# A change to a kernel

A Trainium2 kernel in raw Bass. Each change is traced through the code before it is run; then its result is given, and at the end why.

## The inputs

From the reference program:

~~~python
D_MODEL = 1024
BATCH = 1
SEQ = 1024
DEPTH = 1
HEAD_DIM = 64
FOX_HEADS = 8
SWA_HEADS = 8
SWA_KV_HEADS = 2
SWA_GROUP = SWA_HEADS // SWA_KV_HEADS
FOX_W = FOX_HEADS * HEAD_DIM
SWA_QW = SWA_HEADS * HEAD_DIM
SWA_KVW = SWA_KV_HEADS * HEAD_DIM
MIX_WIDTH = FOX_W + SWA_QW
WINDOW = 128
Q_BLOCK = 128
ROPE_THETA = 10000.0
OFF_FQ = 0
OFF_FK = OFF_FQ + FOX_W
OFF_FV = OFF_FK + FOX_W
OFF_FF = OFF_FV + FOX_W
OFF_SQ = OFF_FF + FOX_HEADS
OFF_SK = OFF_SQ + SWA_QW
OFF_SV = OFF_SK + SWA_KVW
IN_COLS = OFF_SV + SWA_KVW
PEER_HEADS = 8
N_KEYS = 128
N_EXPERTS = N_KEYS * N_KEYS
PEER_DKEY = 256
PEER_HALF = PEER_DKEY // 2
PEER_TOPK = 16
PEER_TOK_BLOCK = 128
LN_EPS = 1e-5
ALPHA = (2.0 * DEPTH) ** 0.25
BETA = (8.0 * DEPTH) ** -0.25
kernel_name = "hymba_fox_swa_sink_peer_deepnorm"
_drawn_inputs = setup_inputs
def setup_inputs(seed: int = 0) -> dict:
    key = jax.random.key(seed)
    ks = jax.random.split(key, 14)
    f32 = jnp.float32
    nrm = lambda k, shape: jax.random.normal(k, shape, dtype=f32)
    x = nrm(ks[0], (BATCH, SEQ, D_MODEL))
    w_in = nrm(ks[1], (DEPTH, D_MODEL, IN_COLS)) * D_MODEL ** -0.5
    b_forget = 0.1 * nrm(ks[2], (DEPTH, FOX_HEADS))
    swa_sinks = 0.1 * nrm(ks[3], (DEPTH, SWA_HEADS))
    w_out = nrm(ks[4], (DEPTH, MIX_WIDTH, D_MODEL)) * MIX_WIDTH ** -0.5 * BETA
    ln1_g = 1.0 + 0.01 * nrm(ks[5], (DEPTH, D_MODEL))
    ln1_b = 0.01 * nrm(ks[6], (DEPTH, D_MODEL))
    w_query = nrm(ks[7], (DEPTH, D_MODEL, PEER_HEADS * PEER_DKEY)) * D_MODEL ** -0.5
    sub_keys = nrm(ks[8], (DEPTH, PEER_HEADS, 2, N_KEYS, PEER_HALF)) * PEER_HALF ** -0.5
    expert_u = nrm(ks[9], (DEPTH, N_EXPERTS, D_MODEL)) * D_MODEL ** -0.5
    expert_v = nrm(ks[10], (DEPTH, N_EXPERTS, D_MODEL)) * BETA
    ln2_g = 1.0 + 0.01 * nrm(ks[11], (DEPTH, D_MODEL))
    ln2_b = 0.01 * nrm(ks[12], (DEPTH, D_MODEL))
    return {"x": x, "w_in": w_in, "b_forget": b_forget, "swa_sinks": swa_sinks, "w_out": w_out,
            "ln1_g": ln1_g, "ln1_b": ln1_b, "w_query": w_query, "sub_keys": sub_keys,
            "expert_u": expert_u, "expert_v": expert_v, "ln2_g": ln2_g, "ln2_b": ln2_b}
def setup_inputs(seed=0):
    import zlib
    import numpy as np
    out = dict(_drawn_inputs(seed))
    spreads = {}
    factors = {'swa_sinks': 51.754, 'ln2_g': 32.004, 'ln2_b': 32.65}
    for name, (base, spread) in spreads.items():
        noise = np.random.default_rng([zlib.crc32(name.encode()), seed]).standard_normal(out[name].shape)
        drawn = base * np.exp(spread * noise) if base else spread * noise
        out[name] = __import__('jax').numpy.asarray(drawn.astype(out[name].dtype))
    for name, factor in factors.items():
        out[name] = (out[name] * factor).astype(out[name].dtype)
    return out
~~~

## The kernel

This version passes the check below. Parts that the changes do not touch are left out, as marked.

~~~python
from contextlib import ExitStack
from dataclasses import dataclass
import numpy as np
import concourse.bass as bass
from concourse import mybir
P = 128
D_MODEL = 1024
SEQ = 1024
KD = D_MODEL // P
TILES = SEQ // P
HEAD_DIM = 64
FOX_HEADS = 8
SWA_HEADS = 8
PAIRS = FOX_HEADS // 2
N_KEYS = 128
PEER_HEADS = 8
TOPK = 16
# ... lines 18 to 20 left out
GATHERED = 3
# ... lines 22 to 26 left out
PICKS = SHARE * GATHERED
TAKES = 2 * TURNS * PICKS
RING = 6
LN_EPS = 1e-5
ALPHA = 2.0 ** 0.25
SCALE = HEAD_DIM ** -0.5
# ... lines 33 to 41 left out
HALVES = ((0, (DENSE + 1) // 2), ((DENSE + 1) // 2, DENSE // 2))
# ... lines 43 to 63 left out
PROBS = 4
# ... lines 65 to 86 left out
def newton_rstd(dve, moments, std, rstd, tmp, moments_done, n_moments, std_done, n_std, step, n):
# ... lines 88 to 90 left out
    dve.tensor_scalar(tmp, moments[:, 1:2], LN_EPS, -0.5, ALU.add, ALU.mult).then_inc(step, 1)
    dve.wait_ge(step, n + 2)
    dve.scalar_tensor_tensor(tmp, tmp, rstd, rstd, ALU.mult, ALU.mult).then_inc(step, 1)
# ... lines 94 to 96 left out
    dve.tensor_tensor(rstd, rstd, tmp, ALU.mult).then_inc(step, 1)
    dve.wait_ge(step, n + 5)
@dataclass
class LocalAttention:
    q_t: list
    sk_t: object
    sv_rows: object
# ... lines 104 to 106 left out
def attention_phase(nc, x_t, w_fox, w_swa, w_skv, w_forget, b_forget, sinks, w_out, consts, mixed_t, neg_c_rows, wide,
                    early, x1_t, ident, iota, local):
    with ExitStack() as ctx:
        sb = lambda name, shape, dt=F32: ctx.enter_context(nc.sbuf_tensor("att_" + name, shape, dt))
        sem = lambda name: ctx.enter_context(nc.semaphore(name))
        xt = wide.rearrange("p c n -> p (c n)").bitcast(BF16).rearrange("p (h c n) -> p h c n", h=2, c=KD)
        flat = lambda at, size: early[:, at:at + size]
        w_raw = flat(0, 3 * KD * P).rearrange("p (j c n) -> p j c n", j=3, c=KD)
        at = 3 * KD * P
        w_pair = flat(at, 6 * KD * P).bitcast(BF16).rearrange("p (k h j c n) -> p k h j c n", k=2, h=2, j=3, c=KD)
        w_o_raw = [flat(at + D_MODEL * c, D_MODEL) for c in range(6)] + [flat(D_MODEL * c, D_MODEL) for c in (1, 2)]
        at += 6 * KD * P
        w_sq = flat(at, 2 * KD * P).bitcast(BF16).rearrange("p (k h c n) -> p k h c n", k=2, h=2, c=KD)
        at += 2 * KD * P
        probs = flat(at, PROBS * SEQ).rearrange("p (k n) -> p k n", k=PROBS)
        raw = flat(at + PROBS * SEQ, SEQ)
# ... lines 123 to 135 left out
        sk_t, sv_rows = local.sk_t, local.sv_rows
        rope_tmp = sb("rope_tmp", [P, SEQ])
        probs_t = sb("probs_t", [P, 2, SEQ])
        neg_max = sb("neg_max", [P, PROBS, 2])
        row_sum = sb("row_sum", [P, PROBS, 2])
# ... lines 141 to 143 left out
        w_kv_raw = probs[:, 0:2].rearrange("p j (c n) -> p j c n", c=KD)
        w_k = (probs[:, 2].bitcast(BF16).rearrange("p (h c n) -> p h c n", h=2, c=KD))
# ... lines 146 to 150 left out
        zeros = probs_t[0:FOX_HEADS, 0]
        s_psum = [ctx.enter_context(nc.psum_tensor(f"s_psum{k}", [P, 2, 512], F32)) for k in range(2)]
        t_psum = [ctx.enter_context(nc.psum_tensor(f"t_psum{k}", [P, 512], F32)) for k in range(2)]
        o_psum = ctx.enter_context(nc.psum_tensor("a_o_psum", [P, P], F32))
        p_psum = ctx.enter_context(nc.psum_tensor("p_psum", [P, 512], F32))
# ... lines 156 to 170 left out
        exp_done, turned, turn_copied = sem("exp_done"), sem("turned"), sem("turn_copied")
        inv_done, normed, pv_done = sem("inv_done"), sem("normed"), sem("pv_done")
        out_hi, out_copied = sem("out_hi"), sem("out_copied")
# ... lines 174 to 176 left out
        with nc.Block() as block:
            @block.sync
            def _(sp):
# ... lines 180 to 183 left out
                for group, (first, count) in enumerate(X_GROUPS[1:], 1):
                    for c in range(first, first + count):
# ... lines 186 to 189 left out
                sp.dma_start(ident[:, :], consts["ident"]).then_inc(const_in, 16)
# ... lines 191 to 197 left out
                def store(pair):
                    sp.wait_ge(out_copied, TILES * (pair + 1))
# ... lines 200 to 203 left out
                def swap(pair):
                    for half in range(2):
                        part = slice(half * 512, half * 512 + 512)
# ... lines 207 to 240 left out
            def _(pe):
# ... lines 242 to 245 left out
                def project_fox(pair, kp, first, last):
                    for piece in range(first, last):
# ... lines 248 to 264 left out
                def project_swa(pair, kp, first, last):
                    for piece in range(first, last):
# ... lines 267 to 299 left out
                for t in range(TILES):
                    mm = pe.transpose(s_psum[1][0:FOX_HEADS, t // 4, t % 4 * P:t % 4 * P + P], f_rows[:, t], ident)
# ... lines 302 to 305 left out
                for t in range(TILES):
                    mm = pe.transpose(t_psum[0][:, t * FOX_HEADS:(t + 1) * FOX_HEADS], c_row[:, t * P:(t + 1) * P],
                                      ident[0:FOX_HEADS, 0:FOX_HEADS])
                mm.then_inc(first_made, 1)
                def scores(pair, kp, u):
# ... lines 311 to 316 left out
                    for half in range((length + 511) // 512):
                        n = min(512, length - half * 512)
                        for hh in range(2):
                            rows = slice(HEAD_DIM * hh, HEAD_DIM * hh + HEAD_DIM)
# ... lines 321 to 326 left out
                def turn(pair, u):
                    qb, n = query_block(pair, u), UNITS * pair + u
                    pe.wait_ge(normed, n + 1)
                    if past(n):
                        pe.wait_ge(turn_copied, n)
                    for b in range(qb + 1):
                        mm = pe.transpose(t_psum[b // 4][:, b % 4 * P:b % 4 * P + P],
                                          probs[:, u % PROBS, b * P:(b + 1) * P], ident[:, :])
                    mm.then_inc(turned, 1)
                def values(pair, kp, m):
# ... lines 337 to 340 left out
                    if past(n):
                        pe.wait_ge(out_copied, n)
                    for b in range(qb + 1):
                        for hh in range(2):
                            dims = slice(HEAD_DIM * hh, HEAD_DIM * hh + HEAD_DIM)
                            mm = pe.matmul(o_psum[dims, :], v_rows[kp][:, b, dims],
                                           probs_t[:, hh, b * P:(b + 1) * P], start=(b == 0), stop=(b == qb))
                    mm.then_inc(pv_done, 1)
                def project(pair, kp, last, first, end):
                    if last:
                        for piece in range(first, end):
                            pair = piece // (2 * KD)
                            project_swa(pair, pair % 2, piece % (2 * KD), piece % (2 * KD) + 1)
                    else:
                        project_fox(pair + 1, 1 - kp, first, end)
# ... lines 356 to 378 left out
            def _(dve):
                for c in range(KD):
                    dve.wait_ge(x_hi, c + 1)
                    dve.tensor_tensor(xt[:, 1, c], x_raw[:, c], xt[:, 0, c], ALU.subtract).then_inc(x_lo, 1)
                    if c == 0:
                        dve.wait_ge(w_hi, 1)
                        dve.tensor_tensor(w_k[:, 1], w_kv_raw[:, 0], w_k[:, 0], ALU.subtract).then_inc(w_lo, 1)
                dve.wait_ge(w_hi, 3)
                dve.tensor_tensor(w_vf[:, 1, :, 0:P], w_kv_raw[:, 1], w_vf[:, 0, :, 0:P], ALU.subtract
                                  ).then_inc(w_lo, 1)
                dve.tensor_tensor(w_vf[:, 1, :, P:VF], w_f_raw[:, :, :], w_vf[:, 0, :, P:VF], ALU.subtract
                                  ).then_inc(w_lo, 1)
                dve.wait_ge(const_in, 16 * 8)
                dve.tensor_copy(ident16[:, :], ident[:, :]).then_inc(const_made, 1)
                dve.tensor_copy(masks16[:, :], masks[:, :]).then_inc(const_made, 1)
                dve.tensor_scalar(neg_sink[:, :, :], sink[:, :, :], -1.0, None, ALU.mult).then_inc(const_made, 1)
                dve.memset(zeros, 0.0).then_inc(const_made, 1)
                dve.wait_ge(first_copied, 1)
                dve.tensor_tensor(sk_t[:, :], raw[:, :], cos[:, :], ALU.mult).then_inc(rope_step, 1)
# ... lines 398 to 400 left out
                dve.tensor_scalar(f_tmp, f_flat, -1.0, None, ALU.mult).then_inc(f_step, 1)
# ... lines 402 to 405 left out
                dve.tensor_tensor(rope_tmp[:, :], s_flat[1], sin[:, :], ALU.mult).then_inc(rope_step, 1)
# ... lines 407 to 409 left out
                dve.tensor_tensor(f_flat, f_tmp, f_flat, ALU.subtract).then_inc(f_step, 1)
# ... lines 411 to 414 left out
                def copy_out(pair, kp, m):
# ... lines 416 to 419 left out
                    cols = slice(qb * P, (qb + 1) * P)
                    dve.tensor_copy(pair_out[:, kp, 0, cols], o_psum[:, :]).then_inc(out_hi, 1)
                    dve.wait_ge(out_hi, TILES * pair + m + 1)
                    dve.tensor_tensor(pair_out[:, kp, 1, cols], o_psum[:, :], pair_out[:, kp, 0, cols], ALU.subtract
                                      ).then_inc(out_copied, 1)
                def rope(pair, half):
                    n = 2 * pair + half
                    part = slice(half * 512, half * 512 + 512)
                    dve.wait_ge(chunk_copied, FOX_CHUNKS * PAIRS + SWA_CHUNKS * pair + half + 1)
                    dve.tensor_tensor(local.q_t[pair][:, part], raw[:, part], cos[:, part], ALU.mult).then_inc(rope_step, 1)
                    dve.wait_ge(shifted_in[half], 64 * (pair + 1))
                    dve.tensor_tensor(rope_tmp[:, part], rope_tmp[:, part], sin[:, part], ALU.mult).then_inc(rope_step, 1)
# ... lines 432 to 434 left out
                def bias_and_max(pair, u):
# ... lines 436 to 443 left out
                    dve.scalar_tensor_tensor(
                        probs[:, u % PROBS, 0:length],
# ... lines 446 to 449 left out
                    dve.tensor_reduce(neg_max[:, u % PROBS, 0:1], probs[:, u % PROBS, 0:length], AX.X, ALU.max,
                                      negate=True).then_inc(max_done, 1)
                def w_o_low(c):
                    dve.wait_ge(w_o_hi, c + 1)
                    dve.tensor_tensor(xt[:, 1, c], w_o_raw[c], xt[:, 0, c], ALU.subtract).then_inc(w_o_lo, 1)
                def normalise(pair, u):
                    n, length = UNITS * pair + u, (query_block(pair, u) + 1) * P
                    dve.wait_ge(exp_done, n + 1)
                    dve.reciprocal(row_sum[:, u % PROBS, 0:1], row_sum[:, u % PROBS, 0:1]).then_inc(inv_done, 1)
                    dve.wait_ge(inv_done, n + 1)
                    dve.tensor_scalar(probs[:, u % PROBS, 0:length], probs[:, u % PROBS, 0:length],
                                      row_sum[:, u % PROBS, 0:1], None, ALU.mult).then_inc(normed, 1)
                def normalise_ahead(pair, u, last):
                    if u + 1 < UNITS:
                        normalise(pair, u + 1)
                    elif not last:
                        normalise(pair + 1, 0)
# ... lines 467 to 496 left out
                normalise(0, 0)
# ... lines 498 to 500 left out
            def _(pool):
                for n in range(2 * PAIRS):
# ... lines 503 to 514 left out
                    pool.tensor_tensor(split[:, 1], raw_w, split[:, 0], ALU.subtract).then_inc(pair_lo, 1)
                pool.wait_ge(rope_step, 6 * PAIRS + 2)
                for c in range(OUT_LOW_BY_POOL):
                    pool.wait_ge(w_o_hi, c + 1)
                    pool.tensor_tensor(xt[:, 1, c], w_o_raw[c], xt[:, 0, c], ALU.subtract).then_inc(w_o_lo, 1)
            @block.scalar
            def _(act):
                def copy_chunk(pair, kp, chunk):
                    act.wait_ge(chunk_done, FOX_CHUNKS * pair + chunk + 1)
                    bank, half = chunk_bank(pair, chunk), chunk % 2
                    part = slice(half * 512, half * 512 + 512)
# ... lines 526 to 533 left out
                def copy_raw(pair, half):
# ... lines 535 to 537 left out
                    part = slice(half * 512, half * 512 + 512)
                    act.activation(raw[:, part], p_psum[:, :], ACT.Copy, scale=SCALE).then_inc(chunk_copied, 1)
                for c in range(KD):
                    for group, (first, count) in enumerate(X_GROUPS):
                        if c == first:
# ... lines 543 to 553 left out
                for k, bank in enumerate(vf_psum):
                    tiles = slice(VF_TILES * k, min(VF_TILES * (k + 1), TILES))
                    act.activation(f_rows[:, tiles], bank[:, 0:tiles.stop - tiles.start, P:VF], ACT.Copy
                                   ).then_inc(first_copied, 1)
                for k, bank in enumerate(vf_psum):
                    tiles = slice(VF_TILES * k, min(VF_TILES * (k + 1), TILES))
                    act.activation(sv_rows[:, tiles], bank[:, 0:tiles.stop - tiles.start, 0:P], ACT.Copy
# ... lines 561 to 570 left out
                def exponentials(pair, u):
                    length = (query_block(pair, u) + 1) * P
                    act.wait_ge(max_done, UNITS * pair + u + 1)
                    act.activation(probs[:, u % PROBS, 0:length], probs[:, u % PROBS, 0:length], ACT.Exp,
                                   bias=neg_max[:, u % PROBS, 0:1], accum_out=row_sum[:, u % PROBS, 0:1]
                                   ).then_inc(exp_done, 1)
                def copy_turned(pair, u):
# ... lines 578 to 582 left out
                    for bank in range((blocks + 3) // 4):
                        width = min(4, blocks - 4 * bank) * P
                        cp = act.activation(probs_t[:, u % 2, bank * 512:bank * 512 + width],
                                            t_psum[bank][:, 0:width], ACT.Copy)
# ... lines 587 to 606 left out
                    attend(pair, pair % 2, last=pair == PAIRS - 1)
def mix_phase(nc, mixed_t, x_rows, ln1_g, ln1_b, w_query, sub_keys, x1_rows, x1_split, wide, early, x1_t, ident,
              keys, local, g_psum, q_done):
    units = TILES * PAIRS
    with ExitStack() as ctx:
        sb = lambda name, shape, dt=F32: ctx.enter_context(nc.sbuf_tensor("mx_" + name, shape, dt))
        sem = lambda name: ctx.enter_context(nc.semaphore("mx_" + name))
        w_q = early.rearrange("p (s c n) -> p s c n", s=SETS, c=KD)
        w_o = wide.rearrange("p c n -> p (c n)").bitcast(BF16).rearrange("p (h c n) -> p h c n", h=2, c=KD)
        sq_t, sk_t, sv_rows = local.q_t, local.sk_t, local.sv_rows
        ident16, masks16, neg_sink = local.ident16, local.masks16, local.neg_sink
        mixed = sb("mixed", [P, 2, 2, PAIRS, P], BF16)
        near = sb("near", [P, 2, 2, PAIRS, P], BF16)
        rows = sb("rows", [P, 2, D_MODEL])
        split = sb("split", [P, 2, 2, KD, P], BF16)
# ... lines 622 to 642 stand in the diff
        x1_t_ready, hi_ready, lo_ready = sem("x1_t_ready"), sem("hi_ready"), sem("lo_ready")
        x1_stored = [sem(f"x1_stored{k}") for k in range(2)]
        split_stored = [sem(f"split_stored{k}") for k in range(2)]
        def window(n):
            t = n // PAIRS
            first = P * max(t - 1, 0)
            return t, n % PAIRS, first, (t + 1) * P - first
        MIX = PAIRS // 2
        NORM, TURN, STEPS = MIX + PAIRS, MIX + 2 * PAIRS - 1, units + PAIRS + 1
        with nc.Block() as block:
            @block.sync
            def _(sp):
                def load_mixed(t):
                    sp.dma_start(mixed[:, t % 2], mixed_t[t]).then_inc(mixed_in[t % 2], 16)
                def load_rows(t):
# ... lines 658 to 681 left out
                    sp.wait_ge(x1_stored[k], 16 * (TILES // 2))
                    sp.wait_ge(split_stored[k], 16 * (TILES // 2))
                sp.wait_ge(keys_in, 16 * (TILES - 4 + 1))
            @block.tensor
            def _(pe):
                def score(n):
                    t, j, first, width = window(n)
                    if n > 0:
                        pe.wait_ge(exp_done, n)
                    for g in range(2):
                        rows_of = slice(HEAD_DIM * g, HEAD_DIM * g + HEAD_DIM)
                        pe.matmul(g_psum[:, g, 0:width], sq_t[j][rows_of, t * P:(t + 1) * P],
                                  sk_t[rows_of, first:first + width], start=True, stop=True)
                    for g in range(2):
                        mm = pe.matmul(g_psum[:, g, 0:width], ident16, masks16[:, 2 * P - width:2 * P],
# ... lines 697 to 703 stand in the diff
                        if n < PAIRS and b % 2:
                            continue
                        mm = pe.transpose(t_psum[:, b * P:(b + 1) * P], probs[:, n % 2, b * P:(b + 1) * P], ident)
                    mm.then_inc(probs_turned, 1)
                def values(n):
                    t, j, first, width = window(n)
# ... lines 710 to 725 stand in the diff
                        if t >= 2:
                            pe.wait_ge(hi_ready, t - 1)
                    if c >= PAIRS:
                        pe.wait_ge(out_copied, PAIRS * t + c - PAIRS + 1)
                    for a, b in ((0, 0), (0, 1), (1, 0)):
                        left = mixed[:, t % 2, a, c] if c < PAIRS else near[:, t % 2, a, c - PAIRS]
                        for half in range(2):
                            mm = pe.matmul(acc[t % 2][:, half * 512:half * 512 + 512], left,
                                           w_o[:, b, c, half * 512:half * 512 + 512],
                                           start=(c == 0 and a + b == 0), stop=(c == KD - 1 and a == 1))
                    if c == KD - 1:
                        mm.then_inc(mix_done, 1)
                def turn_x1(t):
                    pe.wait_ge(x1_done, t + 1)
                    for c in range(KD):
                        mm = pe.transpose(acc[t % 2][:, c * P:(c + 1) * P], rows[:, t % 2, c * P:(c + 1) * P], ident)
                    mm.then_inc(turned, 1)
                def first_queries(first, last):
                    pe.wait_ge(sets_in, 16 * 4)
                    pe.wait_ge(x1_t_ready, DENSE + 1)
                    for unit in range(first, last):
                        for c in range(KD):
                            mm = pe.matmul(g_psum[:, unit // 4, unit % 4 * P:unit % 4 * P + P], w_q[:, unit, c],
                                           x1_t[:, c, DENSE * P:(DENSE + 1) * P],
                                           start=(c == 0), stop=(c == KD - 1))
                        if unit % 4 == 3:
                            mm.then_inc(q_done, 1)
                score(0)
                for n in range(STEPS):
# ... lines 755 to 762 stand in the diff
                        turn_x1((n - TURN) // PAIRS)
                    if 0 <= mixed_tile < TILES:
                        mix(mixed_tile, c)
                    if n < units:
                        values(n)
                    if 0 <= mixed_tile < TILES:
                        mix(mixed_tile, c + 1)
                first_queries(0, 4)
                turn_x1(TILES - 1)
                first_queries(4, 8)
            @block.vector
# ... lines 774 to 785 stand in the diff
                    dve.wait_ge(scored, n + 1)
                    dve.tensor_reduce(neg_max[:, k], g_psum[:, :, 0:width], AX.X, ALU.max, negate=True
                                      ).then_inc(max_step, 1)
                    dve.wait_ge(max_step, n + 1)
# ... lines 790 to 808 stand in the diff
                        dve.wait_ge(rows_in[t % 2], 16 * (t // 2 + 1))
                        dve.wait_ge(mix_done, t + 1)
                        dve.scalar_tensor_tensor(row, row, ALPHA, acc[t % 2][:, :], ALU.mult, ALU.add
                                                 ).then_inc(summed, 1)
                        dve.wait_ge(summed, t + 1)
                        dve.bn_stats(stats[:, 0], row[:, 0:512])
                        dve.bn_stats(stats[:, 1], row[:, 512:1024]).then_inc(stats_done, 1)
                        dve.wait_ge(stats_done, t + 1)
                        dve.nop(nofuse=True)
                        dve.bn_aggr(moments[:, :], stats[:, :, :]).then_inc(moments_done, 1)
                    elif stage_no == 1:
                        newton_rstd(dve, moments[:, :], std[:, :], rstd[:, :], newton[:, :],
                                    moments_done, t + 1, std_done, t + 1, rstd_step, 5 * t)
                    else:
                        if t == 0:
                            dve.wait_ge(ln_in, 32)
                        dve.scalar_tensor_tensor(row, row, moments[:, 0:1], ln_g[:, :], ALU.subtract, ALU.mult
                                                 ).then_inc(centred, 1)
                        dve.wait_ge(centred, t + 1)
# ... lines 828 to 842 stand in the diff
                    width = window(n)[3]
                    act.wait_ge(probs_turned, n + 1)
                    if n > 0:
                        act.wait_ge(values_done, n)
                    act.activation(probs_t[:, :].rearrange("p (g n) -> p g n", g=2)[:, :, 0:width],
                                   t_psum[:, :].rearrange("p (g n) -> p g n", g=2)[:, :, 0:width],
                                   ACT.Copy).then_inc(turn_copied, 1)
                def exponentials(n):
                    width, k = window(n)[3], n % 2
                    act.wait_ge(gap_made, n + 1)
                    if n >= 2:
                        act.wait_ge(probs_turned, n - 1)
                    for g in range(2):
                        act.activation(probs[:, k, g * 256:g * 256 + width], g_psum[:, g, 0:width],
                                       ACT.Exp, bias=neg_max[:, k, g:g + 1], accum_out=row_sum[:, k, g:g + 1])
                    act.activation(sink_exp[:, k], sink_exp[:, k], ACT.Exp).then_inc(exp_done, 1)
# ... lines 859 to 877 left out
                for n in range(STEPS):
                    if n < units:
# ... lines 880 to 882 left out
                    if n + 1 < units:
# ... lines 884 to 888 left out
            def _(pool):
                for t in range(TILES):
                    pool.wait_ge(x1_t_ready, t + 1)
                    pool.wait_ge(hi_ready, t + 1)
                    pool.tensor_tensor(split[:, t % 2, 1], x1_t[:, :, t * P:(t + 1) * P], split[:, t % 2, 0],
                                       ALU.subtract).then_inc(lo_ready, 1)
def routing_phase(nc, gates, gates_late, pick_index, pick_gate, wide, early, x1_t, ident, iota, keys, gates_psum, q_done,
                  load_early, stage_stored, fetch_early, h_psum, xs_in, u_in, u_hi_done, u_lo_done, h_done, load_third_u,
                  u_blocks, h_early, pre_stored):
    with ExitStack() as ctx:
        sem = lambda name: ctx.enter_context(nc.semaphore(name))
        def tiles_in(scope):
            return lambda name, shape, dt=F32: scope.enter_context(nc.sbuf_tensor("rt_" + name, shape, dt))
        w_q = early.rearrange("p (s c n) -> p s c n", s=SETS, c=KD)
        t_psum = [ctx.enter_context(nc.psum_tensor(f"r_t_psum{k}", [P, 512], F32)) for k in range(2)]
        s_psum = [ctx.enter_context(nc.psum_tensor(f"r_s_psum{k}", [P, 512], F32)) for k in range(2)]
        g_psum = [gates_psum[:, k].rearrange("p (j n) -> p j n", n=N_KEYS) for k in range(2)]
        sb = tiles_in(ctx)
# ... lines 907 to 911 left out
        FEW = 4
# ... lines 913 to 926 left out
        HOTS = 2
# ... lines 928 to 938 left out
        cand_made, cand_step, pair_step, low_placed, halved, soft_step, exp_done = (
# ... lines 940 to 944 left out
        SLOTS = P // BATCH
        POOL_BOTH, POOL_LOW = (0, 1, 2, 15), (4, 5, 6, 7, 8)
# ... lines 947 to 959 left out
        def by_pair(row):
            pairs = row.rearrange("p (j two) -> p j two", two=2)
# ... lines 962 to 972 left out
        with nc.Block() as block:
# ... lines 974 to 1010 left out
            def _(pe):
# ... lines 1012 to 1030 left out
                def turn_picks(d, scored):
                    pe.wait_ge(picked_ready, d + GATHERED + 1)
                    pe.wait_ge(s_copied, scored)
                    for j in range(3):
                        mm = pe.transpose(s_psum[0][:, j * P:(j + 1) * P], picked[:, j], ident)
# ... lines 1036 to 1050 left out
                def pre(k, first, last):
                    for piece in range(first, last):
# ... lines 1053 to 1057 left out
                        t, width = HALVES[half]
                        mm = pe.matmul(h_psum[:, half, 0:width * P], u_pre[:, k % 2, c * P:(c + 1) * P],
                                       x1_t[:, c, t * P:(t + width) * P], start=(c == 0), stop=(c == KD - 1))
# ... lines 1061 to 1114 left out
            def _(act):
# ... lines 1116 to 1130 left out
                def copy_pre(k, half):
# ... lines 1132 to 1134 left out
                    t, width = HALVES[half]
                    act.activation(h_out[:, t * P:(t + width) * P], h_psum[:, half, 0:width * P], ACT.Copy
# ... lines 1137 to 1142 left out
                def softmax(t):
                    act.wait_ge(soft_step, 3 * t + 1)
                    act.activation(best[:, :, :], best[:, :, :], ACT.Exp).then_inc(exp_done, 1)
# ... lines 1146 to 1201 left out
            def _(pool):
                def products(t):
# ... lines 1204 to 1206 left out
                    for i0, i1, js in ((0, FEW, TOPK), (FEW, TOPK, FEW)):
                        at, shape = i0 * TOPK, [P, PEER_HEADS, i1 - i0, js]
                        op = pool.tensor_tensor(
                            cand[:, :, at:at + (i1 - i0) * js].rearrange("p h (i j) -> p h i j", j=js),
# ... lines 1211 to 1218 left out
                def gate_batch(d, m):
                    n, slot, first = SLOTS * d + m, m % HOTS, 0 if m in POOL_BOTH else 1
                    pool.wait_ge(high_made, n + 1)
                    pool.tensor_tensor(hot[:, slot, 2 + first:4],
                                       hot[:, slot, 0].unsqueeze(1).broadcast_to(
                                           [P, 2 - first, BATCH // 2, N_KEYS, 2]),
                                       by_pair(gates_t[:, m, first:2].rearrange("p k n -> p (k n)")).rearrange(
                                           "p (k j) n two -> p k j n two", k=2 - first), ALU.mult
                                       ).then_inc(hot_by_pool, 1)
                def step(d):
                    t = d + GATHERED
                    pool.wait_ge(picks_copied, d)
                    pool.tensor_tensor(gates_t[:, :, 1], gate_t[:, :].rearrange("p (m n) -> p m n", n=BATCH),
                                       gates_t[:, :, 0], ALU.subtract).then_inc(gate_split, 1)
# ... lines 1233 to 1254 left out
            def _(dve):
# ... lines 1256 to 1308 left out
                def find_low(t):
                    first, width = FEW * TOPK - FEW * FEW, PEER_HEADS * TOPK
                    dve.wait_ge(cand_step, 5 * t + 5)
                    dve.nop(nofuse=True)
                    dve.tensor_scalar(pair_u[:, 1], pos[:, :], float(first), float(first), ALU.max, ALU.subtract
# ... lines 1314 to 1319 left out
                    dve.tensor_tensor(best[:, :, :], best[:, :, :],
                                      gate_sum[:, :].unsqueeze(2).broadcast_to([P, PEER_HEADS, TOPK]),
                                      ALU.subtract).then_inc(soft_step, 1)
# ... lines 1323 to 1327 left out
                    dve.tensor_scalar(pair_f[:, :, :], pair_i[:, 0], -float(FEW), -float(first), ALU.mult, ALU.add
                                      ).then_inc(pair_step, 1)
                    dve.wait_ge(pair_step, 6 * t + 5)
                    dve.scalar_tensor_tensor(pair_f[:, :, :], pair_i[:, 0], -float(TOPK), pair_f[:, :, :], ALU.mult, ALU.max
# ... lines 1332 to 1341 left out
                    dve.tensor_tensor(found[:, 1], found[:, 1], top_i[:, 1].unsqueeze(2).broadcast_to(
                        [P, TOPK, TOPK, PEER_HEADS]), ALU.mult).then_inc(find_dve, 1)
                def find_high(t):
# ... lines 1345 to 1350 left out
                    dve.tensor_tensor(found[:, 0], found[:, 0], top_i[:, 0].unsqueeze(2).broadcast_to(
                        [P, TOPK, TOPK, PEER_HEADS]), ALU.mult).then_inc(find_dve, 1)
# ... lines 1353 to 1364 left out
                def sum_gates(t):
                    dve.wait_ge(exp_done, t + 1)
                    dve.tensor_reduce(gate_sum[:, :], best[:, :, :], AX.X, ALU.add).then_inc(soft_step, 1)
                def pick_gates(t):
# ... lines 1369 to 1372 left out
                    dve.tensor_tensor(picked[:, 2].rearrange("p (h k) -> p h k", k=TOPK), best[:, :, :],
                                      gate_sum[:, :].unsqueeze(2).broadcast_to([P, PEER_HEADS, TOPK]),
                                      ALU.mult).then_inc(picked_ready, 1)
# ... lines 1376 to 1394 left out
                def keep_picks(t):
                    dve.wait_ge(picked_ready, t + 1)
                    dve.scalar_tensor_tensor(pick_index[:, t], picked[:, 0], float(N_KEYS), picked[:, 1],
                                             ALU.mult, ALU.add)
                    dve.tensor_copy(pick_gate[:, t], picked[:, 2]).then_inc(kept, 1)
                    dve.wait_ge(kept, t + 1)
                def one_hots(d, m):
# ... lines 1402 to 1415 left out
                    dve.tensor_tensor(hot[:, slot, 2:2 + halves],
                                      hot[:, slot, 0].unsqueeze(1).broadcast_to([P, halves, BATCH // 2, N_KEYS, 2]),
                                      by_pair(gates_t[:, m, 0:halves].rearrange("p k n -> p (k n)")).rearrange(
                                          "p (k j) n two -> p k j n two", k=halves), ALU.mult).then_inc(hot_made, 1)
# ... lines 1420 to 1445 left out
EARLY = DENSE * 2 * KD * P // 2 + 4 * D_MODEL
# ... lines 1447 to 1449 left out
HALF = D_MODEL // 2
# ... lines 1451 to 1454 left out
def early_blocks(early):
    at = DENSE * KD * P
    return (early[:, at:at + 2 * D_MODEL].rearrange("p (k n) -> p k n", k=2),
            early[:, at + 2 * D_MODEL:at + 4 * D_MODEL].rearrange("p (k n) -> p k n", k=V_RING))
# ... lines 1459 to 1462 left out
def early_rows(early):
    at = EARLY + 2 * KD * P
    return [early[:, at + r * D_MODEL:at + (r + 1) * D_MODEL] for r in range(EARLY_ROWS)]
# ... lines 1466 to 1469 left out
def split_u_low(dve, u_raw, u_split, arrived, hi_done, lo_done, b):
    dve.wait_ge(arrived[b % 2], 16 * (b // 2 + 1))
    dve.wait_ge(hi_done, b + 1)
    dve.tensor_tensor(u_split[:, b % 2, 1], u_raw[:, b % 2].rearrange("p (c n) -> p c n", c=KD),
                      u_split[:, b % 2, 0], ALU.subtract).then_inc(lo_done, 1)
def u_products(pe, bank, u_split, xs, k, c, halves):
    for part in range(2):
        for xpart in range(2 - part):
            for half in halves:
                first, width = HALVES[half]
                mm = pe.matmul(bank(half)[:, 0:width * P], u_split[:, k, part, c],
                               xs[:, first:first + width, xpart, c, :],
                               start=(c == 0 and part == 0 and xpart == 0), stop=(c == KD - 1 and part == 1))
    return mm
def fetch_row(pool, row, source, pick_index, tile, at, arrived):
    pool.indirect_dma_start(row, None, source, bass.IndirectOffsetOnAxis(ap=pick_index[:, tile, at:at + 1], axis=0)
# ... lines 1486 to 1491 left out
def expert_phase(nc, u_blocks, v_blocks, u_rows, v_rows, gates, gates_late, ln2_g, ln2_b, out,
# ... lines 1493 to 1514 left out
    with ExitStack() as ctx:
        sb = lambda name, shape, dt: ctx.enter_context(nc.sbuf_tensor(name, shape, dt))
        sem = lambda name: ctx.enter_context(nc.semaphore(name))
# ... lines 1518 to 1538 left out
        o_psum = [g_psum[:, k] for k in range(2)] + [
            ctx.enter_context(nc.psum_tensor(f"o_psum{t}", [P, HALF], F32))[:, :] for t in range(2, DENSE)]
        h_spare = ctx.enter_context(nc.psum_tensor("h_spare", [P, 512], F32))
# ... lines 1542 to 1551 left out
        scaled, rows_done, out_stored = sem("scaled2"), sem("rows_done2"), sem("out_stored")
# ... lines 1553 to 1557 left out
        with nc.Block() as block:
            @block.sync
            def _(sp):
# ... lines 1561 to 1575 left out
                def refill(i, r=0, first=False, end=False):
                    for q in range(SPAN):
# ... lines 1578 to 1589 left out
                        if first and q % 2 == 1 and q // 2 < DENSE:
                            load_rows_of_x1(sp, GATHERED + q // 2, GATHERED + q // 2 + 1)
                        if first and q == 2 * DENSE + 1:
                            sp.dma_start(ln_g[:, :], ln2_g.partition_broadcast(P)).then_inc(ln_in, 16)
                        if first and q == 2 * DENSE + 3:
# ... lines 1595 to 1615 left out
                for i in range(PERIODS):
                    refill(i, first=i == 0, end=i == LAST)
# ... lines 1618 to 1622 left out
            def _(act):
# ... lines 1624 to 1626 left out
                def gelu(b):
# ... lines 1628 to 1635 left out
                    for half, (first, width) in enumerate(HALVES if b in UP_INDEX else ()):
                        op = act.activation(act_out[:, b % 2, first * P:(first + width) * P],
                                            h_bank(b, half)[:, 0:width * P], ACT.Gelu)
# ... lines 1639 to 1708 left out
            def _(dve):
                dve.memset(eps[:, :], LN_EPS).then_inc(eps_set, 1)
                def gate_block(b):
# ... lines 1712 to 1716 left out
                    dve.tensor_tensor(rows, rows, gate[:, g % 2, :, q, :], ALU.mult).then_inc(gated, 1)
                def split_w_lo(b):
                    slot = w_slot(b // SPAN, b % SPAN)
                    dve.wait_ge(w_hi_done, b + 1)
                    dve.tensor_tensor(w_split[:, slot, 1], act_out[:, b % 2], w_split[:, slot, 0], ALU.subtract
# ... lines 1722 to 1725 left out
                def split_v_lo(m):
# ... lines 1727 to 1729 left out
                    dve.tensor_tensor(v_split[:, k, 1], v_raw[:, k], v_split[:, k, 0], ALU.subtract
                                      ).then_inc(v_lo_done, 1)
                def add(n, t):
# ... lines 1733 to 1741 left out
                    row = acc[:, GATHERED + t, half * HALF:(half + 1) * HALF]
                    dve.scalar_tensor_tensor(row, row, ALPHA if n < 2 else 1.0, o_psum[t], ALU.mult, ALU.add
                                             ).then_inc(o_added, 1)
                def take(n):
                    tile, i, k, row = n % GATHERED, n // PICKS, n % PICKS // GATHERED, fetched[n % RING]
                    dve.wait_ge(fetched_in[n % RING], 16 * (n // RING + 1))
                    if n < TAKES // 2:
                        dve.tensor_tensor_reduce(row, row, acc[:, tile], 1.0, 0.0,
                                                 ALU.mult, ALU.add, dots[:, k, tile:tile + 1]).then_inc(row_used, 1)
                    else:
                        dve.wait_ge(row_used, n - GATHERED + 1)
                        dve.scalar_tensor_tensor(acc[:, tile], row, dots[:, k, tile:tile + 1], acc[:, tile],
                                                 ALU.mult, ALU.add).then_inc(row_used, 1)
# ... lines 1755 to 1779 left out
                def scale_gathered():
                    dve.wait_ge(row_used, TAKES // 2)
                    for tile in range(GATHERED):
                        dve.tensor_scalar(acc[:, tile], acc[:, tile], ALPHA, None, ALU.mult).then_inc(weigh_step, 1)
                def weigh():
                    dve.wait_ge(dots_gelu, 1)
                    dve.tensor_tensor(dots_all[:, :, :], dots_all[:, :, :], pick_gate[:, :, :], ALU.mult
# ... lines 1787 to 1817 left out
                def scale_rows(t):
                    dve.wait_ge(mean_made, t + 1)
                    dve.scalar_tensor_tensor(acc[:, t], acc[:, t], neg_mean[:, t:t + 1], ln_g[:, :], ALU.add, ALU.mult
                                             ).then_inc(scaled, 1)
                def root(t):
# ... lines 1823 to 1825 left out
                    dve.tensor_scalar(tmp, squares[:, t:t + 1], -0.5 / D_MODEL, -0.5 * LN_EPS, ALU.mult, ALU.add
                                      ).then_inc(rstd_step, 1)
                    dve.wait_ge(rstd_step, 4 * t + 2)
                    dve.scalar_tensor_tensor(tmp, tmp, r, r, ALU.mult, ALU.mult).then_inc(rstd_step, 1)
                    dve.wait_ge(rstd_step, 4 * t + 3)
                    dve.scalar_tensor_tensor(r, tmp, 1.5, r, ALU.add, ALU.mult).then_inc(rstd_step, 1)
                def finish(t):
                    dve.wait_ge(scaled, t + 1)
                    dve.wait_ge(rstd_step, 4 * t + 4)
                    dve.scalar_tensor_tensor(acc[:, t], acc[:, t], rstd[:, t:t + 1], ln_b[:, :], ALU.mult, ALU.add
# ... lines 1836 to 1864 left out
            def _(pe):
# ... lines 1866 to 1879 left out
                def block_of_tile(r, half, q, t):
                    k = (SPAN * half + q) % V_RING
                    for part, vpart in ((0, 0), (0, 1), (1, 0)):
                        mm = pe.matmul(o_psum[t], w_split[:, w_slot(r, q), part, t * P:(t + 1) * P],
# ... lines 1884 to 1919 left out
def shape_constants():
    token = np.arange(SEQ, dtype=np.float32)
    half = HEAD_DIM // 2
# ... lines 1923 to 1925 left out
    for d in range(P):
        rot[d + half if d % HEAD_DIM < half else d - half, d] = 1.0
    q, k = np.arange(P)[:, None], np.arange(P)[None, :]
    masks = np.concatenate([np.where(k > q, 0.0, LOW), np.where(k <= q, 0.0, LOW)], 1).astype(np.float32)
    return {
        "ident": np.eye(P, dtype=np.float32),
        "rot": rot,
        "cos": np.tile(np.cos(angle).astype(np.float32), (P // half, 1)),
        "sin": np.tile(np.sin(angle).astype(np.float32), (P // half, 1)) * np.where(
            np.arange(P) % HEAD_DIM < half, -1, 1).astype(np.float32)[:, None],
# ... lines 1936 to 1940 left out
def laid_out(x, w_in, b_forget, swa_sinks, w_out, ln1_g, ln1_b, w_query, sub_keys, expert_u, expert_v,
             ln2_g, ln2_b):
    fox = FOX_HEADS * HEAD_DIM
    w, x = w_in[0], x[0]
    swa = 3 * fox + FOX_HEADS
    skv = swa + SWA_HEADS * HEAD_DIM
    beside = (np.arange(SWA_HEADS * HEAD_DIM).reshape(2, PAIRS, HEAD_DIM).transpose(1, 0, 2)).ravel()
# ... lines 1948 to 1970 left out
def build(nc, dram, out):
# ... lines 1972 to 1979 left out
    with ExitStack() as ctx:
        sb = lambda name, shape, dt=F32: ctx.enter_context(nc.sbuf_tensor(name, shape, dt))
        sem = lambda name: ctx.enter_context(nc.semaphore(name))
# ... lines 1983 to 2003 left out
        def fetch_early(pool):
            for n, row in enumerate(early_rows(early)):
                fetch_row(pool, row, dram["u_rows"], pick_index, n % GATHERED, n // GATHERED, fetched_in[n])
        def load_rows_of_x1(sp, first, last):
            for t in range(first, last):
                sp.dma_start(wide[:, t], x1_rows[(DENSE + t) % TILES]
                             ).then_inc(acc_in if t < GATHERED else dense_in, 16)
        with ExitStack() as routing, ExitStack() as attention:
            rt = lambda name, shape, dt=F32: routing.enter_context(nc.sbuf_tensor(name, shape, dt))
            at = lambda name, shape, dt=F32: attention.enter_context(nc.sbuf_tensor(name, shape, dt))
            x1_t, keys = rt("x1_t", [P, KD, SEQ])[:, :, :], rt("keys", [P, SETS, N_KEYS])[:, :, :]
            ident, iota = rt("ident_sb", [P, P])[:, :], rt("iota_sb", [P, N_KEYS])[:, :]
            q_done = routing.enter_context(nc.semaphore("q_done"))
            local = LocalAttention(
                q_t=[at(f"sq_t{j}", [P, SEQ])[:, :] for j in range(PAIRS)], sk_t=at("sk_t", [P, SEQ])[:, :],
                sv_rows=at("sv_rows", [P, TILES, P])[:, :, :], ident16=at("ident16", [P, P], BF16)[:, :],
                masks16=at("masks16", [P, 2 * P], BF16)[:, :], neg_sink=at("neg_sink", [P, PAIRS, 2])[:, :, :])
            attention_phase(nc, dram["x_t"], dram["w_fox"], dram["w_swa"], dram["w_skv"], dram["w_forget"],
                            dram["b_forget"], dram["sinks"], dram["w_out"], dram, mixed_t, neg_c_rows, wide, early,
                            x1_t, ident, iota, local)
            g_psum = ctx.enter_context(nc.psum_tensor("g_psum", [P, 2, 512], F32))
            mix_phase(nc, mixed_t, dram["x_rows"], dram["ln1_g"], dram["ln1_b"], dram["w_query"],
                      dram["sub_keys"], x1_rows, x1_split, wide, early, x1_t, ident, keys, local, g_psum, q_done)
            attention.close()
            h_psum = ctx.enter_context(nc.psum_tensor("h_psum", [P, 2, 512], F32))
            routing_phase(nc, gates, gates_late, pick_index, pick_gate, wide, early, x1_t, ident, iota, keys, g_psum, q_done,
# ... lines 2030 to 2046 left out
~~~

## The check

Each version is built for the chip and then run in the instruction-level simulator with its race detector on. The run must end, and the outputs must be finite and agree with the reference within bounds. A version can fail by a data race, a semaphore race, a deadlock, NaN or inf, wrong values, a read of memory that it has not written, or a refusal by the build. The simulator fills memory that was never written with NaN and refuses most reads of bytes that still belong to an earlier tile. The race detector takes semaphore waits and drains, with what follows from them, as order. Queue order serves between TensorE's matmuls and transposes, except in the row-tile case below; on another engine it does not order a compute instruction's write after an earlier compute instruction's read, whatever the distance. It also counts as data races, when nothing orders them, two engines on one PSUM bank and 32-partition quadrant, reads included; two matmuls from different row tiles of one tiling mode into one bank and quadrant; and two Pool instructions in which different Q7 cores both read or both write the same 16 partitions, the cores being counted from each operand's start partition. A wait on an engine's compute instruction covers its earlier compute instructions. Most reads of SBUF or PSUM bytes last written under another tensor's name are refused, padding included.

## Change 1, to the kernel above

~~~diff
--- before.py
+++ after.py
@@ -622,21 +622,20 @@
         ln_g, ln_b = sb("ln_g", [P, D_MODEL]), sb("ln_b", [P, D_MODEL])
         probs = sb("probs", [P, 2, 4 * P])
         probs_t = sb("probs_t", [P, 4 * P])
-        o_rows = sb("o_rows", [P, P])
         neg_max, row_sum, sink_exp = sb("neg_max", [P, 2, 2]), sb("row_sum", [P, 2, 2]), sb("sink_exp", [P, 2, 2])
         eps = sb("eps", [P, 1])
         stats, moments = sb("stats", [P, 2, 6]), sb("moments", [P, 2])
         std, rstd, newton = sb("std", [P, 1]), sb("rstd", [P, 1]), sb("newton", [P, 1])
         acc = [ctx.enter_context(nc.psum_tensor(f"mx_acc{k}", [P, D_MODEL], F32)) for k in range(2)]
         t_psum = ctx.enter_context(nc.psum_tensor("mx_t_psum", [P, 4 * P], F32))
-        o_psum = ctx.enter_context(nc.psum_tensor("mx_o_psum", [P, 2, P], F32))
+        o_psum = ctx.enter_context(nc.psum_tensor("mx_o_psum", [P, P], F32))
         ln_in, keys_in, sets_in = sem("ln_in"), sem("keys_in"), sem("sets_in")
         mixed_in = [sem(f"mixed_in{k}") for k in range(2)]
         rows_in = [sem(f"rows_in{k}") for k in range(2)]
         scored, max_step, neg_max_made, gap_made = sem("scored"), sem("max_step"), sem("neg_max_made"), sem("gap_made")
         exp_done, probs_turned, turn_copied = sem("exp_done"), sem("probs_turned"), sem("turn_copied")
-        sum_step, inv_made, values_done, out_scaled = sem("sum_step"), sem("inv_made"), sem("values_done"), sem("out_scaled")
-        out_turned, out_high, out_copied = sem("out_turned"), sem("out_high"), sem("out_copied")
+        sum_step, inv_made, normed, values_done = sem("sum_step"), sem("inv_made"), sem("normed"), sem("values_done")
+        out_high, out_copied = sem("out_high"), sem("out_copied")
         eps_set, mix_done, summed, stats_done = sem("eps_set"), sem("mix_done"), sem("summed"), sem("stats_done")
         moments_done, std_done, rstd_step = sem("moments_done"), sem("std_done"), sem("rstd_step")
         centred, x1_done, turned = sem("centred"), sem("x1_done"), sem("turned")
@@ -697,7 +696,7 @@
                                        start=False, stop=True, skip_group_check=True)
                     mm.then_inc(scored, 1)
                 def turn_probs(n):
-                    pe.wait_ge(exp_done, n + 1)
+                    pe.wait_ge(normed, n + 1)
                     if n > 0:
                         pe.wait_ge(turn_copied, n)
                     for b in range(4):
@@ -710,16 +709,12 @@
                     pe.wait_ge(turn_copied, n + 1)
                     if n > 0:
                         pe.wait_ge(out_copied, n)
-                    for g in range(2):
-                        cols = slice(HEAD_DIM * g, HEAD_DIM * g + HEAD_DIM)
-                        for b in range(width // P):
-                            at = (2 * g + b) * P
-                            mm = pe.matmul(o_psum[:, 0, cols], probs_t[:, at:at + P],
-                                           sv_rows[:, first // P + b, cols], start=(b == 0), stop=(b == width // P - 1))
+                    for b in range(width // P):
+                        for g in range(2):
+                            dims, at = slice(HEAD_DIM * g, HEAD_DIM * g + HEAD_DIM), (2 * g + b) * P
+                            mm = pe.matmul(o_psum[dims, :], sv_rows[:, first // P + b, dims],
+                                           probs_t[:, at:at + P], start=(b == 0), stop=(b == width // P - 1))
                     mm.then_inc(values_done, 1)
-                def turn_out(n):
-                    pe.wait_ge(out_scaled, n + 1)
-                    pe.transpose(o_psum[:, 1], o_rows[:, :], ident).then_inc(out_turned, 1)
                 def mix(t, c):
                     if c == 0:
                         pe.wait_ge(mixed_in[t % 2], 16 * (t // 2 + 1))
@@ -755,8 +750,6 @@
                     mixed_tile, c = (n - MIX) // PAIRS, 2 * ((n - MIX) % PAIRS)
                     if n < units:
                         turn_probs(n)
-                    if 0 < n <= units:
-                        turn_out(n - 1)
                     if n + 1 < units:
                         score(n + 1)
                     if n >= TURN and (n - TURN) % PAIRS == 0 and (n - TURN) // PAIRS < TILES - 1:
@@ -774,12 +767,12 @@
             def _(dve):
                 def copy_out(n):
                     t, j = n // PAIRS, n % PAIRS
-                    dve.wait_ge(out_turned, n + 1)
+                    dve.wait_ge(values_done, n + 1)
                     if j == 0 and t >= 2:
                         dve.wait_ge(mix_done, t - 1)
-                    dve.tensor_copy(near[:, t % 2, 0, j], o_psum[:, 1]).then_inc(out_high, 1)
+                    dve.tensor_copy(near[:, t % 2, 0, j], o_psum[:, :]).then_inc(out_high, 1)
                     dve.wait_ge(out_high, n + 1)
-                    dve.tensor_tensor(near[:, t % 2, 1, j], o_psum[:, 1], near[:, t % 2, 0, j], ALU.subtract
+                    dve.tensor_tensor(near[:, t % 2, 1, j], o_psum[:, :], near[:, t % 2, 0, j], ALU.subtract
                                       ).then_inc(out_copied, 1)
                 def maxima(n):
                     (t, j, _, width), k = window(n), n % 2
@@ -790,19 +783,17 @@
                     dve.tensor_tensor(neg_max[:, k], neg_max[:, k], neg_sink[:, j], ALU.min).then_inc(neg_max_made, 1)
                     dve.wait_ge(neg_max_made, n + 1)
                     dve.tensor_tensor(sink_exp[:, k], neg_max[:, k], neg_sink[:, j], ALU.subtract).then_inc(gap_made, 1)
-                def scale_out(n):
-                    k = n % 2
+                def normalise(n):
+                    k, width = n % 2, window(n)[3]
                     dve.wait_ge(exp_done, n + 1)
                     dve.tensor_tensor(row_sum[:, k], row_sum[:, k], sink_exp[:, k], ALU.add).then_inc(sum_step, 1)
                     dve.wait_ge(sum_step, n + 1)
                     dve.reciprocal(row_sum[:, k], row_sum[:, k]).then_inc(inv_made, 1)
-                    dve.wait_ge(values_done, n + 1)
                     dve.wait_ge(inv_made, n + 1)
                     for g in range(2):
-                        cols = slice(HEAD_DIM * g, HEAD_DIM * g + HEAD_DIM)
-                        scaled = dve.tensor_scalar(o_rows[:, cols], o_psum[:, 0, cols], row_sum[:, k, g:g + 1], None,
-                                                   ALU.mult)
-                    scaled.then_inc(out_scaled, 1)
+                        row = probs[:, k, g * 256:g * 256 + width]
+                        scaled = dve.tensor_scalar(row, row, row_sum[:, k, g:g + 1], None, ALU.mult)
+                    scaled.then_inc(normed, 1)
                 def norm(t, stage_no):
                     row = rows[:, t % 2]
                     if stage_no == 0:
@@ -828,15 +819,16 @@
                         dve.scalar_tensor_tensor(row, row, rstd[:, :], ln_b[:, :], ALU.mult, ALU.add).then_inc(x1_done, 1)
                 dve.memset(eps[:, :], LN_EPS).then_inc(eps_set, 1)
                 maxima(0)
+                normalise(0)
                 for n in range(STEPS):
                     if 0 < n <= units:
                         copy_out(n - 1)
                     if n + 1 < units:
                         maxima(n + 1)
-                    if n < units:
-                        scale_out(n)
                     if n >= NORM and (n - NORM) % PAIRS < 3:
                         norm((n - NORM) // PAIRS, (n - NORM) % PAIRS)
+                    if n + 1 < units:
+                        normalise(n + 1)
             @block.scalar
             def _(act):
                 def copy_turned(n):
~~~

### Trace

1. Hunks, all in `mix_phase`.
- Hunk 1: drops SBUF `o_rows`; `o_psum` goes from `[P, 2, P]` to `[P, P]`; drops `out_scaled` and `out_turned`, adds `normed`.
- Hunk 2: `turn_probs` waits on `normed` in place of `exp_done`.
- Hunk 3: `values` swaps operands (`sv_rows` stationary, `probs_t` moving), writes `o_psum[dims, :]`, loops b outside g; `turn_out` is removed.
- Hunk 4: the `turn_out(n - 1)` call leaves the PE loop.
- Hunk 5: `copy_out` waits on `values_done` and reads `o_psum[:, :]`.
- Hunk 6: `scale_out` becomes `normalise`, which scales `probs` in place and raises `normed`.
- Hunk 7: `normalise(0)` before the DVE loop, `normalise(n + 1)` at the end of trip n.

2. Constants. units = 32, MIX = 2, NORM = 6, TURN = 9, STEPS = 37. `window(n)` gives width 128 and first 0 for n < 4, width 256 otherwise; n = 31 gives t = 7, first = 768. `o_psum` is now 512 bytes per partition and still fits one bank.

3. Shapes and meaning of `values`. `sv_rows[:, first // P + b, dims]` is [128 keys, 64]; `probs_t[:, at:at + P]` is [128 keys, 128 queries]. The product is [64 dims, 128 queries], written at partition 0 or 64. This is the layout the old transpose of `o_rows` produced: dims on partitions, queries on columns. Both operands are fp32 in SBUF. For n = 31 the tiles are 6 and 7 of 8. For n = 0 only `at` = 0 and 256 are read, the blocks that `copy_turned` fills with `[:, :, 0:width]`.

4. Do the interleaved groups spoil each other? For n = 4 the order is (b0,g0,start), (b0,g1,start), (b1,g0), (b1,g1). The Trainium skill, "PSUM — Partial Sum Buffer", states that a first matmul clears the written-bits only on the 32-partition quadrants it writes, and that groups in different quadrants of one bank are independent. g0 writes quadrants 0-1, g1 quadrants 2-3, so the second start leaves g0's bits set. All four matmuls contract over 128 rows, so they differ in column tile only and no row-tile conflict arises.

5. Scaling. `row_sum[:, k, g:g + 1]` is per query, and `probs` has queries on partitions before the transpose. Scaling there equals the old scaling of the output rows. The slices are `g * 256:g * 256 + width`, exactly the bytes `exponentials` writes under the name `probs`. `neg_max` is the minimum with `neg_sink`, so either the row maximum or the sink term contributes 1 and the reciprocal is finite. In-place with identical input and output, all starting at partition 0, is a legal VectorE operand.

6. `probs` slot k = n % 2. ACT writes it in `exponentials(n)`; `dve.wait_ge(exp_done, n + 1)` orders `normalise(n)` after that, the increment on the last activation covering the earlier two. PE reads after `pe.wait_ge(normed, n + 1)`; `normed` sits on the g = 1 instruction and covers g = 0, which touches disjoint columns. Can `exponentials(n + 2)` overwrite early? `act.wait_ge(probs_turned, n - 1)` at unit n + 2 asks for n + 1, meaning `turn_probs(n)` done, which itself followed `normalise(n)`.

7. `row_sum[:, k]`. The add, reciprocal and scalar read are separated by `sum_step` and `inv_made` waits at n + 1. The next `accum_out` into that slot, unit n + 2, follows `normed` n + 1 through the chain of step 6, so all reads are finished.

8. `sink_exp[:, k]`: is the write in `maxima(n + 2)` ordered after the read in `normalise(n)`'s add? DVE order is trip n-1: `normalise(n)`; trip n: `maxima(n+1)`, `normalise(n+1)`; trip n+1: `maxima(n+2)`. `dve.wait_ge(sum_step, n + 1)` follows the add directly, so the read is complete before any later DVE instruction. `neg_max[:, k]` is read by ACT as bias; `dve.wait_ge(exp_done, n + 1)` in `normalise(n)` precedes `maxima(n + 2)`.

9. The `o_psum` bank, PE against DVE. `copy_out(n)` reads after `values_done` n + 1. `values(n + 1)` writes after `pe.wait_ge(out_copied, n)` evaluated at n + 1, that is n + 1, raised by the subtract, the last read of `copy_out(n)`. For n = 0 nothing precedes. For n = 31, `copy_out(31)` runs in DVE trip 32 with `values_done` = 32. No other printed line touches this tensor. Every partition and column read is written: 2 × 64 partitions, 128 columns.

10. Waits that leave. `turn_out` carried `out_scaled`, which guarded `o_rows` and `o_psum[:, 1]`, both gone. `scale_out` carried `values_done` on DVE; `copy_out` now carries it. `exp_done` leaves `turn_probs`, yet `normed` n + 1 implies it. `score(n)` keeps `pe.wait_ge(exp_done, n)` for `g_psum`. That ACT event follows `gap_made`, hence the reduce of `g_psum`. `first_queries` writes `g_psum` after the loop; PE passed `normed` 32, which implies `exp_done` 32.

11. `near`. The WAR on slot t % 2 keeps `dve.wait_ge(mix_done, t - 1)`. PE reads after `out_copied` PAIRS·t + c − PAIRS + 1. For t = 0: trip 4 runs `mix(0,4)` and `mix(0,5)`, needing 1 and 2; trip 5 needs 3 and 4. `copy_out(3)` needs only `values(3)` of PE trip 3.

12. Deadlock by trips. PE trip n: `turn_probs(n)`, `score(n+1)`, `turn_x1`, `mix`, `values(n)`, `mix`. DVE trip n: `copy_out(n-1)`, `maxima(n+1)`, `norm`, `normalise(n+1)`. Start: `score(0)`, `maxima(0)`, exp 0, `normalise(0)`, `turn_probs(0)`, `score(1)`. `maxima(n+1)` needs `score(n+1)` of PE trip n, which needs `normed` n + 1 from DVE trip n−1. `values(n)` needs `copy_out(n-1)`, first in DVE trip n, which needs PE trip n−1 only.

13. `norm` now sits before `normalise(n + 1)`. Stage 0 for t = 0 is DVE trip 6 and needs `mix_done` 1, raised by `mix(0,7)` in PE trip 5. `turn_x1(0)` in PE trip 9 needs `x1_done` 1 from DVE trip 8. `copy_out(8)` in DVE trip 9 needs `mix_done` 1, long raised. The last tile: `mix(7,7)` in PE trip 33, `norm(7, 0..2)` in DVE trips 34-36. Each of these points backwards in trips.

14. ACT order. Lines 859-888 are left out; the printed loop has an `n < units` block and then an `n + 1 < units` block. `copy_turned(n)` needs `probs_turned` n + 1, hence `normalise(n)`, hence `exponentials(n)`, which the old `exp_done` wait in `turn_probs` also demanded earlier. `exponentials(n+1)` needs `gap_made` n + 2 from `maxima(n+1)`, which precedes `norm` and `normalise(n+1)` on DVE. Stage 1, DVE trip 7, waits on `std_done`, whose ACT line is not printed. It needs `moments_done` from DVE trip 6, which precedes `normalise(7)`. A cycle would need the square root queued behind ACT work that depends on `normed` 9; work such as `copy_turned(7)` needs only `normed` 8 from DVE trip 6. The printed lines show no such cycle.

15. Semaphore counts. `normed`, `sum_step`, `inv_made` each rise 32 times (once before the loop, then n + 1 = 1..31), from one engine each, and the largest wait is 32.

16. Weighing. No fault is found in the printed lines. The riskiest new access is the DVE read of `o_psum[:, :]` against the next unit's matmuls, closed by `pe.wait_ge(out_copied, n)`; next is the in-place scaling of `probs`, closed by `normed` and `probs_turned`. The remaining doubt is the unprinted place of the ACT square root. The version is expected to pass.

Verdict before the run: it passes the check (chance of passing: 88 in 100).

### Result

The version passed the check. It also gave the right result on a Trainium2 chip.

## Why change 1 passed

A near version failed with a data race:

~~~text
PsumBankConflict: PSUM bank conflict (core 0): PE WRITE(mx_o_psum) and the earlier DVE READ(mx_o_psum) both use PSUM bank 7, partitions 0-31, and nothing orders them: the earlier instruction is DVE instruction #389 and engine PE is only synchronized with DVE instructions through #387.
Prior Instruction I-5335 : DVE TensorTensor wait:S[mx_out_high]>=1 out=[dt.bfloat16@mx_near_set+512:[[2048, 128], [1, 128]]] in=[dt.float32@mx_o_psum_set:[[256, 128], [1, 128]], dt.bfloat16@mx_near_set:[[2048, 128], [1, 128]]] op=AluOpType.subtract  update:S[mx_out_copied]++1
[cut]
~~~

From that version to this one:

~~~diff
--- before.py
+++ after.py
@@ -629,5 +629,5 @@
         acc = [ctx.enter_context(nc.psum_tensor(f"mx_acc{k}", [P, D_MODEL], F32)) for k in range(2)]
         t_psum = ctx.enter_context(nc.psum_tensor("mx_t_psum", [P, 4 * P], F32))
-        o_psum = ctx.enter_context(nc.psum_tensor("mx_o_psum", [P, 2, P], F32))
+        o_psum = ctx.enter_context(nc.psum_tensor("mx_o_psum", [P, P], F32))
         ln_in, keys_in, sets_in = sem("ln_in"), sem("keys_in"), sem("sets_in")
         mixed_in = [sem(f"mixed_in{k}") for k in range(2)]
@@ -708,10 +708,10 @@
                     t, j, first, width = window(n)
                     pe.wait_ge(turn_copied, n + 1)
-                    if n > 1:
-                        pe.wait_ge(out_copied, n - 1)
+                    if n > 0:
+                        pe.wait_ge(out_copied, n)
                     for b in range(width // P):
                         for g in range(2):
                             dims, at = slice(HEAD_DIM * g, HEAD_DIM * g + HEAD_DIM), (2 * g + b) * P
-                            mm = pe.matmul(o_psum[dims, n % 2], sv_rows[:, first // P + b, dims],
+                            mm = pe.matmul(o_psum[dims, :], sv_rows[:, first // P + b, dims],
                                            probs_t[:, at:at + P], start=(b == 0), stop=(b == width // P - 1))
                     mm.then_inc(values_done, 1)
@@ -771,7 +771,7 @@
                     if j == 0 and t >= 2:
                         dve.wait_ge(mix_done, t - 1)
-                    dve.tensor_copy(near[:, t % 2, 0, j], o_psum[:, n % 2]).then_inc(out_high, 1)
+                    dve.tensor_copy(near[:, t % 2, 0, j], o_psum[:, :]).then_inc(out_high, 1)
                     dve.wait_ge(out_high, n + 1)
-                    dve.tensor_tensor(near[:, t % 2, 1, j], o_psum[:, n % 2], near[:, t % 2, 0, j], ALU.subtract
+                    dve.tensor_tensor(near[:, t % 2, 1, j], o_psum[:, :], near[:, t % 2, 0, j], ALU.subtract
                                       ).then_inc(out_copied, 1)
                 def maxima(n):
~~~

The easiest place to break is the `o_psum` bank, which `values` writes on TensorE and `copy_out` now reads directly on VectorE. The rule comes from the check and from the Trainium skill, "PSUM — Partial Sum Buffer": two engines on one bank and quadrant must be ordered, even at disjoint columns.

`pe.wait_ge(out_copied, n)` keeps it right. `out_copied` is raised by the subtract, the last read in `copy_out`, so `values(1)` waits for 1 and starts after `copy_out(0)` ends. In the other direction `dve.wait_ge(values_done, n + 1)` holds the reads back.

The near version kept `[P, 2, P]`, alternated `o_psum[dims, n % 2]`, and waited only `if n > 1` for `out_copied` n − 1. Both halves total 2 × 128 × 4 = 1024 bytes per partition, inside one 2 KiB bank, so alternating separated addresses but not banks. The message names the reader: I-5335, the subtract with `wait:S[mx_out_high]>=1`, which is `copy_out(0)`, on bank 7, partitions 0-31. The PE write is likely `values(1)`, which had no `out_copied` wait there; PE was synchronized only through #387, before #389. The skill says such an overlap raises `PSUM_COLLISION` on the chip and corrupts reads; the near version on a chip is not run.

The trace in hindsight. Step 9 decided it: it paired `pe.wait_ge(out_copied, n)` with the subtract in `copy_out`, the same ordering whose loss failed the near version. Step 14 rested on left-out lines: the ACT loop order and the square root that raises `std_done`. The pass settles that no cycle exists there. Step 4's claim that the interleaved groups in quadrants 0-1 and 2-3 keep their written-bits is borne out by the right result on the chip.

To carry over. When a change makes VectorE read a PSUM tile that TensorE rewrites every unit, check that the next unit's matmul waits on the semaphore of the last read, or on one that implies it. Two slots inside one 2 KiB bank that share a quadrant do not allow that wait to lag by a unit.
